# A change to a kernel

A Trainium2 kernel in Tile for eight cores. Each change is traced through the code before it is run; then its result is given, and at the end why.

## The inputs

From the reference program:

~~~python
D_MODEL = 1024
BATCH = 1
SEQ = 1024
DEPTH = 1
CHUNK = 64
EPS = 1e-6
ROPE_THETA = 10000.0
GLA_HEADS = 4
GLA_DK = 64
GLA_DV = 128
GLA_GATE_RANK = 16
GLA_TAU = 16.0
DSA_HEADS = 4
DSA_HEAD_DIM = 128
IDX_HEADS = 4
IDX_DIM = 64
TOPK_MAX = 256
Q_BLOCK = 128
D_FF = 4 * D_MODEL
GLA_QK = GLA_HEADS * GLA_DK
GLA_V = GLA_HEADS * GLA_DV
DSA_Q = DSA_HEADS * DSA_HEAD_DIM
IDX_Q = IDX_HEADS * IDX_DIM
SPLITS = (GLA_QK, GLA_QK, GLA_V, GLA_GATE_RANK, GLA_V, DSA_Q, DSA_HEAD_DIM, DSA_HEAD_DIM, IDX_Q, IDX_DIM, IDX_HEADS)
D_IN = sum(SPLITS)
D_MIX = GLA_V + DSA_Q
kernel_name = 'hymba_gla_dsa_sandwich_block'
_drawn_inputs = setup_float32
def setup_float32(seed: int = 0) -> dict:
    key = jax.random.key(0)
    ks = jax.random.split(key, 16)
    f32 = jnp.float32
    def gain(k, shape):
        return 1.0 + 0.02 * jax.random.normal(k, shape, f32)
    return {
        'x': jax.random.normal(ks[0], (BATCH, SEQ, D_MODEL), f32),
        'norm_mix_pre': gain(ks[1], (DEPTH, D_MODEL)),
        'w_in': jax.random.normal(ks[2], (DEPTH, D_MODEL, D_IN), f32) * D_MODEL ** -0.5,
        'gla_gate_w2': jax.random.normal(ks[3], (DEPTH, GLA_GATE_RANK, GLA_QK), f32) * GLA_GATE_RANK ** -0.5,
        'gla_gate_b': 0.1 * jax.random.normal(ks[4], (DEPTH, GLA_QK), f32),
        'gla_norm_w': gain(ks[5], (DEPTH, GLA_DV)),
        'idx_k_norm_w': gain(ks[6], (DEPTH, IDX_DIM)),
        'idx_k_norm_b': 0.02 * jax.random.normal(ks[7], (DEPTH, IDX_DIM), f32),
        'w_out': jax.random.normal(ks[8], (DEPTH, D_MIX, D_MODEL), f32) * D_MIX ** -0.5,
        'norm_mix_post': gain(ks[9], (DEPTH, D_MODEL)),
        'norm_ffn_pre': gain(ks[10], (DEPTH, D_MODEL)),
        'w_ff1': jax.random.normal(ks[11], (DEPTH, D_MODEL, D_FF), f32) * D_MODEL ** -0.5,
        'w_ff2': jax.random.normal(ks[12], (DEPTH, D_FF, D_MODEL), f32) * D_FF ** -0.5,
        'norm_ffn_post': gain(ks[13], (DEPTH, D_MODEL)),
    }
def setup_float32(seed=0):
    import zlib
    import numpy as np
    out = dict(_drawn_inputs(seed))
    spreads = {}
    factors = {'gla_norm_w': 3.386,
     'idx_k_norm_w': 200.0,
     'idx_k_norm_b': 200.0,
     'norm_mix_post': 10.294,
     'norm_ffn_pre': 43.38,
     'norm_ffn_post': 54.207}
    for name, (base, spread) in spreads.items():
        noise = np.random.default_rng([zlib.crc32(name.encode()), seed]).standard_normal(out[name].shape)
        drawn = base * np.exp(spread * noise) if base else spread * noise
        out[name] = __import__('jax').numpy.asarray(drawn.astype(out[name].dtype))
    for name, factor in factors.items():
        out[name] = (out[name] * factor).astype(out[name].dtype)
    return out
def setup_inputs():
    return {k: jnp.asarray(v).astype(jnp.bfloat16) for k, v in setup_float32(0).items()}
~~~

## The kernel

This version passes the check below.

~~~python
import numpy as np
import ml_dtypes
import concourse.bass as bass
import concourse.tile as tile
from concourse import mybir
BF = mybir.dt.bfloat16
F32 = mybir.dt.float32
I16 = mybir.dt.int16
A = mybir.AluOpType
AF = mybir.ActivationFunctionType
GROUPS = [list(range(8))]
EPS = 1e-6
KTOP = 256.0
NEG = -(2.0 ** 126)
BIG = 2.0 ** 100
def input_shard_spec():
    return {"x": (None, ("core_a", "core_b", "hbm"), None)}
def _tables():
    pos = np.arange(1024, dtype=np.float32)
    def cs(d):
        inv = (np.float32(10000.0) ** (-np.arange(0, d, 2, dtype=np.float32) / np.float32(d))).astype(np.float32)
        ang = (pos[:, None] * inv[None, :]).astype(np.float32)
        return np.cos(ang), np.sin(ang)
    cd, sd = cs(128)
    ci, si = cs(64)
    tab = np.zeros((1024, 210), np.float32)
    tab[:, 0:64], tab[:, 64:128] = cd, sd
    tab[:, 128:160], tab[:, 160:192] = ci, si
    tab[:, 192] = (np.arange(1024) // 64 + 1) * 64
    core = np.arange(1024) // 128
    tab[:, 194:202] = (np.arange(8)[None, :] < core[:, None]).astype(np.float32)
    tri = np.zeros((128, 4, 128), ml_dtypes.bfloat16)
    j, i = np.meshgrid(np.arange(128), np.arange(128), indexing="ij")
    same = (j // 64) == (i // 64)
    tri[:, 0] = (same & (j <= i)) / -16.0
    tri[:, 1] = (same & (j > i)) / -16.0
    tri[:, 2] = (j <= i) / -16.0
    tri[:, 3] = (j > i) / -16.0
    return tab, tri
def kernel(tc, ins, outs):
    nc = tc.nc
    V, S, G, T = nc.vector, nc.scalar, nc.gpsimd, nc.tensor
    out = outs[0]
    tab_np, tri_np = _tables()
    tab_d = nc.inline_tensor(tab_np, name="tabc")
    tri_d = nc.inline_tensor(tri_np.reshape(128, 512), name="tric")
    from contextlib import ExitStack
    with ExitStack() as st:
        wp = st.enter_context(tc.tile_pool(name="wp", bufs=1))
        cp = st.enter_context(tc.tile_pool(name="cp", bufs=1))
        ps = st.enter_context(tc.tile_pool(name="ps", bufs=2, space=bass.MemoryType.PSUM))
        st.enter_context(tc.manual_schedule())
        def psmm(name):
            return ps.tile([128, 512], F32, name=name, tag="b", bufs=8)
        def pstp(name):
            return ps.tile([128, 8, 128], BF, name=name, tag="b", bufs=8)
        def after(inst, *deps):
            for d in deps:
                tc.add_manual_dep(inst.ins, d.ins.name, mybir.DependencyInfo(
                    mybir.DependencyClass.Sync, mybir.DependencyReason.DATA), reason="pace")
        kv = cp.tile([128, 8, 386], BF, name="kv")
        uall = cp.tile([128, 8, 260], BF, name="uall")
        ex1 = ExitStack()
        cc1 = ex1.enter_context(tc.collective(replica_groups=GROUPS, shared_outs=[kv[:]], sems=1, stream="kv"))
        x_sb = cp.tile([128, 1024], BF, name="x_sb")
        nc.sync.dma_start(x_sb[:], ins["x"][0])
        lnw = cp.tile([128, 64], BF, name="lnw")
        lnb = cp.tile([128, 64], BF, name="lnb")
        nrm = cp.tile([16, 128], BF, name="nrm")
        S.dma_start(nrm[0:8, :], ins["norm_mix_pre"][0].rearrange("(k p) -> k p", p=128))
        S.dma_start(nrm[8:16, :], ins["norm_ffn_pre"][0].rearrange("(k p) -> k p", p=128))
        for t, nm in ((lnw, "idx_k_norm_w"), (lnb, "idx_k_norm_b")):
            small = S.dma_start(t[:], ins[nm][0:1, :].broadcast_to([128, 64]))
        w_in = ins["w_in"][0].rearrange("(k p) n -> p k n", p=128)
        w1_d = ins["w_ff1"][0].rearrange("(k p) n -> p k n", p=128)
        w2_d = ins["w_ff2"][0].rearrange("(k p) n -> p k n", p=128)
        wo_d = ins["w_out"][0].rearrange("(k p) n -> p k n", p=128)
        wA = wp.tile([128, 8, 580], BF, name="wA", offset=0)
        wB = wp.tile([128, 8, 512], BF, name="wB", offset=9280)
        wV = wp.tile([128, 8, 512], BF, name="wV", offset=9280 + 8192)
        wL = wp.tile([128, 8, 16], BF, name="wL", offset=9280 + 16384)
        wQ = wp.tile([128, 8, 512], BF, name="wQ", offset=9280 + 16640)
        wR = wp.tile([128, 8, 512], BF, name="wR", offset=9280 + 16640 + 8192)
        o0 = 9280 + 16640 + 16384
        o1 = o0 + 16384
        wo = wp.tile([128, 8, 1024], BF, name="wo", offset=o0)
        w1o = [o1, o1 + 8192, o1 + 16384, o1 + 24576, 0, 8192, o1, o1 + 8192]
        w2o = [o1 + 32768, o1 + 40960, o1 + 49152, o1 + 57344, 16384, 24576, o1 + 32768, o1 + 40960]
        for k0 in range(0, 8, 4):
            nc.sync.dma_start(wA[:, k0:k0 + 4, :], w_in[:, k0:k0 + 4, 2064:2644])
        S.preload_act_table_set("natural_log_exp_and_others")
        pid = S.partition_id()
        tab = cp.tile([128, 210], F32, name="tab")
        S.dma_start(tab[:], tab_d[bass.ds(pid * 128, 128), :])
        nc.sync.dma_start(wL[:], w_in[:, :, 1024:1040])
        tri = cp.tile([128, 4, 128], BF, name="tri")
        w2g = cp.tile([17, 256], BF, name="w2g")
        glw = cp.tile([128, 1], BF, name="glw")
        glf = cp.tile([128, 1], F32, name="glf")
        after(nc.sync.dma_start(wB[:], w_in[:, :, 0:512]), small)
        nc.sync.dma_start(w2g[0:16, :], ins["gla_gate_w2"][0])
        nc.sync.dma_start(w2g[16:17, :], ins["gla_gate_b"][0:1, :])
        nc.sync.dma_start(tri[:], tri_d[:, :].rearrange("p (a b) -> p a b", a=4))
        nc.sync.dma_start(glw[:], ins["gla_norm_w"][0].rearrange("(p a) -> p a", a=1))
        wz = cp.tile([128, 512], BF, name="wz")
        V.memset(wz[:], 0.0)
        ident = cp.tile([128, 128], BF, name="ident")
        ones_b = cp.tile([128, 128], BF, name="ones_b")
        G.memset(ones_b[:], 1.0)
        G.affine_select(ident[:], ones_b[:], [[-1, 128]], base=0, channel_multiplier=1,
                        compare_op=A.is_equal, fill=0.0)
        epsc = cp.tile([128, 1], F32, name="epsc")
        V.memset(epsc[:], EPS)
        bigc = cp.tile([128, 2], F32, name="bigc")
        V.memset(bigc[:, 0:1], -256 * BIG)
        V.memset(bigc[:, 1:2], -BIG)
        lnk = cp.tile([128, 1], F32, name="lnk")
        V.memset(lnk[:], -float(np.log(1024.0)))
        ones_s = cp.tile([128, 1], BF, name="ones_s")
        V.memset(ones_s[:], -1.0 / 16.0)
        glT = cp.tile([17, 128], BF, name="glT")
        V.memset(glT[:], 1.0)
        mine = cp.tile([128, 386], BF, name="mine")
        V.memset(mine[:, 384:386], 1.0)
        junk = cp.tile([128, 1024], BF, name="junk")
        junka = cp.tile([128, 1024], BF, name="junka")
        iot = cp.tile([128, 1024], mybir.dt.int32, name="iot", tag="B4")
        G.iota(iot[:], [[1, 1024]], base=0, channel_multiplier=0)
        qdB = cp.tile([128, 2, 2, 128], BF, name="qdB")
        G.memset(qdB[:], 0.0)
        iqB = cp.tile([128, 2, 2, 128], BF, name="iqB")
        G.memset(iqB[:], 0.0)
        SinB = cp.tile([128, 2, 2, 128], BF, name="SinB")
        G.memset(SinB[:], 0.0)
        Em = [cp.tile([128, 2, 16], F32, name=f"Em{i}") for i in range(2)]
        for e in Em:
            G.memset(e[:], 0.0)
        def warm(dst, n, lhs=None):
            for _ in range(n):
                T.matmul(dst, wz[:, 0:128] if lhs is None else lhs, wz[:], start=True, stop=True)
        def rsq(name, src, scale, bias):
            L = cp.tile([128, 1], F32, name=name + "L")
            S.activation(L[:], src, AF.Ln, scale=scale, bias=bias)
            r = cp.tile([128, 1], F32, name=name)
            S.activation(r[:], L[:], AF.Exp, scale=-0.5)
            return r
        pa = psmm("pa")
        warm(pa[:], 8)
        ssx = cp.tile([128, 1], F32, name="ssx")
        S.activation(junka[:], x_sb[:], AF.Square, accum_out=ssx[:])
        rstd = rsq("rstd", ssx[:], 1.0 / 1024, epsc[:])
        npt = pstp("npt")
        xT_p = pstp("xT_p")
        xT = cp.tile([128, 8, 128], BF, name="xT", tag="X2")
        T.transpose(npt[:, 0, 0:16], nrm[:], ident[0:16, 0:16])
        for k in range(8):
            T.transpose(xT_p[:, k, :], x_sb[:, k * 128:(k + 1) * 128], ident[:])
        nw = cp.tile([128, 16], F32, name="nw")
        V.tensor_copy(nw[:], npt[:, 0, 0:16])
        for hh in range(2):
            V.tensor_tensor(xT[:, hh * 4:hh * 4 + 4, :], xT_p[:, hh * 4:hh * 4 + 4, :],
                            nw[:, hh * 4:hh * 4 + 4].unsqueeze(2).broadcast_to([128, 4, 128]), A.mult)
        lt1 = cp.tile([128, 2, 2, 32], F32, name="lt1")
        lt2 = cp.tile([128, 2, 2, 32], F32, name="lt2")
        lnB = cp.tile([128, 2, 32], F32, name="lnB")
        for a in range(2):
            cb = tab[:, 128 + 32 * a:160 + 32 * a].unsqueeze(1).broadcast_to([128, 2, 32])
            G.tensor_tensor(lt1[:, a], lnw[:].rearrange("p (a d) -> p a d", a=2), cb, A.mult)
            G.tensor_tensor(lt2[:, a], lnb[:].rearrange("p (a d) -> p a d", a=2), cb, A.mult)
        G.tensor_tensor(lnB[:, 0], lt2[:, 0, 0], lt2[:, 1, 1], A.subtract)
        G.tensor_tensor(lnB[:, 1], lt2[:, 0, 1], lt2[:, 1, 0], A.add)
        def rope(eng, name, src, dst, c, s, H, d2, tags=(None, None)):
            t1 = cp.tile([128, H, 2, d2], F32, name=name + "t1", tag=tags[0] or name + "t1")
            t2 = cp.tile([128, H, 2, d2], F32, name=name + "t2", tag=tags[1] or name + "t2")
            cb = c.unsqueeze(1).unsqueeze(1).broadcast_to([128, H, 2, d2])
            sb = s.unsqueeze(1).unsqueeze(1).broadcast_to([128, H, 2, d2])
            eng.tensor_tensor(t1[:], src, cb, A.mult)
            eng.tensor_tensor(t2[:], src, sb, A.mult)
            eng.tensor_tensor(dst[:, :, 0, :], t1[:, :, 0, :], t2[:, :, 1, :], A.subtract)
            eng.tensor_tensor(dst[:, :, 1, :], t1[:, :, 1, :], t2[:, :, 0, :], A.add)
        pb = psmm("pb")
        for k0 in (0, 4):
            for k in range(k0, k0 + 4):
                T.matmul(pb[:, 0:68], xT[:, k, :], wA[:, k, 512:580], start=(k == 0), stop=(k == 7))
            for k in range(k0, k0 + 4):
                T.matmul(pa[:], xT[:, k, :], wA[:, k, 0:512], start=(k == 0), stop=(k == 7))
        ikw = cp.tile([128, 68], F32, name="ikw")
        S.activation(ikw[:], pb[:, 0:68], AF.Identity, scale=rstd[:])
        bst = cp.tile([128, 6], F32, name="bst")
        V.bn_stats(bst[:], ikw[:, 0:64])
        mv = cp.tile([128, 2], F32, name="mv")
        V.bn_aggr(mv[:], bst[:])
        lrs = rsq("lrs", mv[:, 1:2], 1.0, epsc[:])
        tabr = cp.tile([128, 192], F32, name="tabr")
        V.tensor_scalar(tabr[:], tab[:, 0:192], rstd[:], None, A.mult)
        kt1 = cp.tile([128, 2, 32], F32, name="kt1")
        kt2 = cp.tile([128, 2, 32], F32, name="kt2")
        ikv = ikw[:, 0:64].rearrange("p (a d) -> p a d", a=2)
        V.scalar_tensor_tensor(kt1[:], ikv, mv[:, 0:1], lt1[:, 0], A.subtract, A.mult)
        V.scalar_tensor_tensor(kt2[:], ikv, mv[:, 0:1], lt1[:, 1], A.subtract, A.mult)
        ko = cp.tile([128, 2, 32], F32, name="ko")
        V.tensor_tensor(ko[:, 0], kt1[:, 0], kt2[:, 1], A.subtract)
        V.tensor_tensor(ko[:, 1], kt1[:, 1], kt2[:, 0], A.add)
        kr = cp.tile([128, 2, 128], BF, name="kr")
        V.scalar_tensor_tensor(kr[:, 0, :].rearrange("p (c n) -> p c n", c=2),
                               ko[:].rearrange("p a d -> p (a d)").unsqueeze(1).broadcast_to([128, 2, 64]), lrs[:],
                               lnB[:].rearrange("p a d -> p (a d)").unsqueeze(1).broadcast_to([128, 2, 64]), A.mult, A.add)
        rope(V, "dk", pa[:, 0:128].rearrange("p (h a d) -> p h a d", h=1, a=2),
             kr[:, 1, :].rearrange("p (h a d) -> p h a d", h=1, a=2), tabr[:, 0:64], tabr[:, 64:128], 1, 64)
        pl = psmm("pl")
        for k in range(8):
            T.matmul(pl[:, 0:16], xT[:, k, :], wL[:, k, :], start=(k == 0), stop=(k == 7))
        glr = cp.tile([128, 16], BF, name="glr")
        S.activation(glr[:], pl[:, 0:16], AF.Identity, scale=rstd[:])
        S.activation(mine[:, 256:384], pa[:, 128:256], AF.Identity, scale=rstd[:])
        pz = psmm("pz")
        warm(pz[:], 5)
        krT = pstp("krT")
        T.transpose(krT[:, 0, :], kr[:, 0, :], ident[:])
        glT_p = pstp("glT_p")
        T.transpose(glT_p[0:16, 0, :], glr[:], ident[:])
        warm(pz[:], 2)
        T.transpose(krT[:, 1, :], kr[:, 1, :], ident[:])
        S.activation(glT[0:16, :], glT_p[0:16, 0, :], AF.Identity)
        S.activation(mine[:, 0:256], krT[:, 0:2, :].rearrange("p a b -> p (a b)"), AF.Identity)
        (rs1,) = cc1.sems
        inc = cc1.remote_dma_broadcast_einops(kv[:], mine[:], remote_sem=rs1, repeat="R p c -> S p R c")
        cc1.wait_inc(rs1, inc, acquire=[kv[:]])
        ex1.close()
        ex2 = ExitStack()
        cc2 = ex2.enter_context(tc.collective(replica_groups=GROUPS, shared_outs=[uall[:]], sems=1, stream="u"))
        gate = cp.tile([128, 1], F32, name="gate")
        trig = G.memset(gate[:], 0.0)
        chain = [nc.sync.dma_start(wV[:], w_in[:, :, 512:1024])]
        after(chain[0], trig)
        def paced(dst, src):
            d = nc.sync.dma_start(dst, src)
            after(d, chain[-2] if len(chain) > 1 else trig)
            chain.append(d)
        paced(wQ[:], w_in[:, :, 1552:2064])
        paced(wR[:], w_in[:, :, 1040:1552])
        paced(wo[:, 0:4], wo_d[:, 0:4])
        paced(wo[:, 4:8], wo_d[:, 4:8])
        wpost = cp.tile([128, 1024], BF, name="wpost")
        wfpost = cp.tile([128, 1024], BF, name="wfpost")
        nc.sync.dma_start(wpost[:], ins["norm_mix_post"][0:1, :].broadcast_to([128, 1024]))
        nc.sync.dma_start(wfpost[:], ins["norm_ffn_post"][0:1, :].broadcast_to([128, 1024]))
        w1, w2 = [], []
        for g in range(8):
            w1.append(wp.tile([128, 8, 512], BF, name=f"w1_{g}", offset=w1o[g]))
            w2.append(wp.tile([128, 4, 1024], BF, name=f"w2_{g}", offset=w2o[g]))
            paced(w1[g][:], w1_d[:, :, g * 512:(g + 1) * 512])
            paced(w2[g][:], w2_d[:, 4 * g:4 * g + 4, :])
        iq = cp.tile([128, 4, 2, 32], BF, name="iq")
        rope(V, "iq", pa[:, 256:512].rearrange("p (h a d) -> p h a d", h=4, a=2), iq[:], tabr[:, 128:160],
             tabr[:, 160:192], 4, 32, ("M2", "E2"))
        wi = cp.tile([128, 4], F32, name="wi")
        V.tensor_scalar(wi[:], ikw[:, 64:68], 1.0 / 16.0, None, A.mult)
        dg = cp.tile([128, 4, 128], BF, name="dg")
        for h in range(4):
            V.tensor_scalar(dg[:, h, :], ident[:], wi[:, h:h + 1], None, A.mult)
        bias = cp.tile([128, 1024], BF, name="bias", tag="bias")
        V.tensor_scalar(bias[:], iot[:], tab[:, 192:193], NEG, A.is_ge, A.mult)
        tabq = cp.tile([128, 128], F32, name="tabq")
        V.tensor_scalar(tabq[:], tabr[:, 0:128], 128 ** -0.5, None, A.mult)
        rstd8 = cp.tile([128, 1], F32, name="rstd8")
        V.tensor_scalar(rstd8[:], rstd[:], 0.125, None, A.mult)
        warm(pz[:], 3)
        T.matmul(pz[:, 0:256], glT[:], w2g[:], start=True, stop=True)
        iqT_p = pstp("iqT_p")
        iqv = iq[:].rearrange("p h a d -> p (h a d)")
        for pr in range(2):
            T.transpose(iqT_p[:, pr, :], iqv[:, pr * 128:(pr + 1) * 128], ident[:])
        ga = cp.tile([128, 256], F32, name="ga", tag="R2")
        gs = cp.tile([128, 2, 256], BF, name="gs")
        S.activation(ga[:], pz[:, 0:256], AF.Abs)
        S.activation(gs[:, 0], pz[:, 0:256], AF.Relu, scale=-1.0)
        S.activation(ga[:], ga[:], AF.Exp, scale=-1.0)
        S.activation(gs[:, 1], ga[:], AF.Ln, bias=1.0)
        for j in range(2):
            S.activation(iqB[j * 64:j * 64 + 64, :, j, :], iqT_p[j * 64:j * 64 + 64, 0:2, :], AF.Identity)
        pqk = psmm("pqk")
        for k in range(8):
            T.matmul(pqk[:], xT[:, k, :], wB[:, k, :], start=(k == 0), stop=(k == 7))
        cums = [psmm("cum0"), psmm("cum1")]
        for a in (3, 1, 2, 0):
            for i in range(2):
                T.matmul(cums[a // 2][:, (a % 2) * 256:(a % 2) * 256 + 256], tri[:, a, :], gs[:, i], start=(i == 0),
                         stop=(i == 1))
        gq = cp.tile([128, 256], BF, name="gq")
        gk = cp.tile([128, 256], BF, name="gk")
        E = cp.tile([128, 4, 256], BF, name="E")
        Einv = cp.tile([128, 256], BF, name="Einv")
        S.activation(gk[:], pqk[:, 256:512], AF.Identity, scale=rstd[:])
        S.activation(E[:, 3], cums[1][:, 256:512], AF.Exp)
        S.activation(gq[:], pqk[:, 0:256], AF.Identity, scale=rstd8[:])
        prods = cp.tile([128, 5, 256], BF, name="prods", tag="P2")
        G.tensor_tensor(prods[:, 4, :], gk[:], E[:, 3, :], A.mult)
        def heads(name, shape):
            return [cp.tile(shape, BF, name=f"{name}{h}", tag=f"H{h}") for h in range(4)]
        rl = heads("rl", [128, 1024])
        s = cp.tile([128, 1024], BF, name="s")
        sc = [psmm(f"sc{hf}") for hf in range(2)]
        for hf in range(2):
            T.matmul(sc[hf][:], ident[:], bias[:, hf * 512:(hf + 1) * 512], start=True, stop=False)
        def score(i):
            h, hf = i // 2, i % 2
            T.matmul(sc[hf][:], dg[:, h, :], rl[h][:, hf * 512:(hf + 1) * 512], start=False, stop=(h == 3))
        for i in range(8):
            h, hf = i // 2, i % 2
            il = psmm("il")
            T.matmul(il[:], iqB[:, h // 2, h % 2, :], kv[:, hf * 4:hf * 4 + 4, 0:128], start=True, stop=True)
            dst = rl[h][:, hf * 512:(hf + 1) * 512]
            if i in (0, 2, 4, 6):
                S.activation(dst, il[:], AF.Relu)
            else:
                V.tensor_scalar(dst, il[:], 0.0, None, A.max)
            if i >= 3:
                score(i - 3)
        for i in range(5, 8):
            score(i)
        S.activation(s[:, 0:512], sc[0][:], AF.Identity)
        V.tensor_copy(s[:, 512:1024], sc[1][:])
        pv_ = psmm("pv_")
        for k in range(8):
            T.matmul(pv_[:], xT[:, k, :], wV[:, k, :], start=(k == 0), stop=(k == 7))
        gv = cp.tile([128, 512], BF, name="gv")
        S.activation(gv[:], pv_[:], AF.Identity, scale=rstd[:])
        pB = psmm("pB")
        for pr in range(2):
            for i in range(2):
                T.matmul(pB[:, pr:pr + 1], gs[:, i, pr * 128:(pr + 1) * 128], ones_s[:], start=(i == 0), stop=(i == 1))
        Bs = cp.tile([128, 2], F32, name="Bs")
        S.activation(Bs[:], pB[:, 0:2], AF.Identity)
        pu = psmm("pu")
        for h in range(4):
            r, pr = (h % 2) * 64, h // 2
            T.matmul(pu[r:r + 64, pr * 128:pr * 128 + 128], prods[:, 4, h * 64:(h + 1) * 64],
                     gv[:, h * 128:(h + 1) * 128], start=True, stop=True)
        mine2 = cp.tile([128, 260], BF, name="mine2")
        S.activation(mine2[:, 0:256], pu[:, 0:256], AF.Identity)
        G.tensor_copy(mine2[:, 256:258], Bs[:])
        G.tensor_tensor(mine2[:, 258:260], Bs[:], mine2[:, 256:258], A.subtract)
        (rs2,) = cc2.sems
        inc = cc2.remote_dma_broadcast_einops(uall[:], mine2[:], remote_sem=rs2, repeat="R p c -> S p R c")
        cc2.wait_inc(rs2, inc, acquire=[uall[:]])
        ex2.close()
        S.activation(Einv[:], cums[0][:, 0:256], AF.Exp, scale=-1.0)
        S.activation(E[:, 0:2], cums[0][:].rearrange("p (a b) -> p a b", a=2), AF.Exp)
        S.activation(E[:, 2], cums[1][:, 0:256], AF.Exp)
        G.tensor_tensor(prods[:, 0, :], gq[:], E[:, 0, :], A.mult)
        G.tensor_tensor(prods[:, 1, :], gk[:], Einv[:], A.mult)
        G.tensor_tensor(prods[:, 2, :], gk[:], E[:, 1, :], A.mult)
        G.tensor_tensor(prods[:, 3, :], gq[:], E[:, 2, :], A.mult)
        pq = psmm("pq")
        for k in range(8):
            T.matmul(pq[:], xT[:, k, :], wQ[:, k, :], start=(k == 0), stop=(k == 7))
        dqs = cp.tile([128, 4, 2, 64], F32, name="dqs", tag="F2")
        S.activation(dqs[:], pq[:].rearrange("p (h a d) -> p h a d", h=4, a=2), AF.Identity)
        dq = cp.tile([128, 4, 2, 64], BF, name="dq")
        rope(G, "dq", dqs[:], dq[:], tabq[:, 0:64], tabq[:, 64:128], 4, 64, ("D2", "C4"))
        gT_p = pstp("gT_p")
        for a in range(4):
            for pr in range(2):
                T.transpose(gT_p[:, a * 2 + pr, :], prods[:, a, pr * 128:(pr + 1) * 128], ident[:])
        gT = cp.tile([128, 6, 128], BF, name="gT")
        S.activation(gT[:], gT_p[:, 2:8, :], AF.Identity)
        for j in range(2):
            S.activation(qdB[j * 64:j * 64 + 64, :, j, :], gT_p[j * 64:j * 64 + 64, 0:2, :], AF.Identity)
        pat = psmm("pat")
        patv = pat[:].rearrange("p (a h b) -> p a h b", a=2, h=2)
        for pr in range(2):
            T.matmul(patv[:, pr], gT[:, pr, :], qdB[:, pr], start=True, stop=True)
        for pr in range(2):
            T.matmul(patv[0:64, pr, :, 64:128], gT[:, 2 + pr, 0:64], qdB[:, pr, :, 64:128], start=True, stop=True)
        atr = cp.tile([128, 4, 128], BF, name="atr", tag="R1")
        S.activation(atr[:], pat[:].rearrange("p (h b) -> p h b", h=4), AF.Identity)
        pr_ = psmm("pr_")
        for k in range(8):
            T.matmul(pr_[:], xT[:, k, :], wR[:, k, :], start=(k == 0), stop=(k == 7))
        rr = cp.tile([128, 512], F32, name="rr", tag="bias")
        S.activation(rr[:], pr_[:], AF.Identity, scale=rstd[:])
        qT_p = pstp("qT_p")
        dqv = dq[:].rearrange("p h a d -> p h (a d)")
        for h in range(4):
            T.transpose(qT_p[:, h, :], dqv[:, h, :], ident[:])
        se = cp.tile([128, 512], F32, name="se", tag="F2")
        S.activation(se[:], rr[:], AF.Abs)
        lt = tab[:, 194:202]
        Bm = cp.tile([128, 2, 8], F32, name="Bm")
        G.tensor_tensor(Bm[:], uall[:, :, 256:258].rearrange("p r c -> p c r"),
                        uall[:, :, 258:260].rearrange("p r c -> p c r"), A.add)
        ltb = lt.unsqueeze(1).broadcast_to([128, 2, 8])
        G.tensor_tensor(Em[0][:, :, 0:7], Bm[:, :, 1:8], lt[:, 1:8].unsqueeze(1).broadcast_to([128, 2, 7]), A.mult)
        for i, d in enumerate((1, 2, 4)):
            G.tensor_tensor(Em[(i + 1) % 2][:, :, 0:8], Em[i % 2][:, :, 0:8], Em[i % 2][:, :, d:8 + d], A.add)
        Ex = cp.tile([128, 2, 8], F32, name="Ex")
        S.activation(Ex[:], Em[1][:, :, 0:8], AF.Exp)
        Wm = cp.tile([128, 2, 8], F32, name="Wm")
        G.tensor_tensor(Wm[:], Ex[:], ltb, A.mult)
        UW = cp.tile([128, 8, 2, 128], BF, name="UW", tag="C4")
        G.tensor_tensor(UW[:], uall[:, :, 0:256].rearrange("p r (a b) -> p r a b", a=2),
                        Wm[:].rearrange("p a r -> p r a").unsqueeze(3).broadcast_to([128, 8, 2, 128]), A.mult)
        S.activation(se[:], se[:], AF.Exp, scale=-1.0)
        S.activation(se[:], se[:], AF.Ln, bias=1.0)
        mr = cp.tile([128, 512], F32, name="mr", tag="B4")
        S.activation(mr[:], rr[:], AF.Relu, scale=-1.0)
        qT = cp.tile([128, 4, 128], BF, name="qT")
        S.activation(qT[:], qT_p[:, 0:4, :], AF.Identity)
        mb = cp.tile([128, 1024], BF, name="mb", tag="M2")
        mx = cp.tile([128, 4], F32, name="mx")
        dm = cp.tile([128, 4, 128], BF, name="dm")
        rs4 = cp.tile([128, 4], F32, name="rs4")
        lg = heads("lg", [128, 1024])
        pT, sts, pos = [None] * 4, {}, {}
        def logits(h):
            for hf in range(2):
                dl = psmm("dl")
                T.matmul(dl[:], qT[:, h, :], kv[:, hf * 4:hf * 4 + 4, 128:256], start=True, stop=True)
                S.activation(lg[h][:, hf * 512:(hf + 1) * 512], dl[:], AF.Identity)
        def rowmax(h):
            V.tensor_tensor_reduce(junk[:], lg[h][:], mb[:], 1.0, -3.0e38, A.add, A.max, mx[:, h:h + 1])
            V.tensor_scalar(dm[:, h, :], ident[:], mx[:, h:h + 1], -1.0, A.mult, A.mult)
        def qk(h, warm_on=None):
            sts[h] = [ps.tile([128, 4, 128], F32, name=f"st{i}", tag="b", bufs=8) for i in range(2)]
            if warm_on is not None:
                warm(sts[h][0][:].rearrange("p a b -> p (a b)"), 8, warm_on[:, 0:128])
            for i in range(2):
                for c in range(4):
                    T.matmul(sts[h][i][:, c, :], kv[:, i * 4 + c, 128:256], qT[:, h, :], start=(c == 0), stop=False,
                             skip_group_check=True)
        def mask(h):
            for i in range(2):
                for c in range(4):
                    r = i * 4 + c
                    T.matmul(sts[h][i][:, c, :], mb[:, r * 128:(r + 1) * 128], ident[:], start=False, stop=False,
                             skip_group_check=True)
        def expo(h):
            pT[h] = cp.tile([128, 8, 128], BF, name=f"pT{h}", tag=f"H{h}")
            for i in range(2):
                for c in range(4):
                    T.matmul(sts[h][i][:, c, :], ones_b[:], dm[:, h, :], start=False, stop=True, skip_group_check=True)
                S.activation(pT[h][:, i * 4:i * 4 + 4, :], sts[h][i][:], AF.Exp)
        def pv(h):
            pos[h] = psmm("po")
            for r in range(8):
                T.matmul(pos[h][:, 0:129], pT[h][:, r, :], kv[:, r, 256:385], start=(r == 0), stop=(r == 7))
        def norm(h):
            V.reciprocal(rs4[:, h:h + 1], pos[h][:, 128:129])
            V.tensor_scalar(mix[:, 512 + h * 128:512 + (h + 1) * 128], pos[h][:, 0:128], rs4[:, h:h + 1], None, A.mult)
        for h in range(4):
            logits(h)
        atm = cp.tile([128, 4, 128], BF, name="atm")
        G.affine_select(atm[:], atr[:], [[0, 4], [1, 128]], base=0, channel_multiplier=-1, compare_op=A.is_ge, fill=0.0)
        G.tensor_tensor(se[:], se[:], mr[:], A.add)
        S.activation(se[:], se[:], AF.Exp, scale=-1.0)
        sr = cp.tile([128, 4, 128], BF, name="sr")
        G.tensor_tensor(sr[:], rr[:].rearrange("p (h b) -> p h b", h=4), se[:].rearrange("p (h b) -> p h b", h=4), A.mult)
        G.tensor_copy(glf[:], glw[:])
        pS = psmm("pS")
        for r in range(8):
            T.matmul(pS[:, 0:256], ident[:], UW[:, r, :, :], start=(r == 0), stop=(r == 7))
        for j in range(2):
            S.activation(SinB[j * 64:j * 64 + 64, :, j, :],
                         pS[j * 64:j * 64 + 64, 0:256].rearrange("p (a b) -> p a b", a=2), AF.Identity)
        pg = psmm("pg")
        for pr in range(2):
            for j in range(2):
                h = pr * 2 + j
                T.matmul(pg[:, h * 128:(h + 1) * 128], atm[:, h, :], gv[:, h * 128:(h + 1) * 128],
                         start=(h == 0), stop=False, skip_group_check=True)
            T.matmul(pg[:, pr * 256:pr * 256 + 256], gT[:, 4 + pr, :], SinB[:, pr], start=False, stop=True,
                     skip_group_check=True)
        gss = cp.tile([128, 4], F32, name="gss")
        for h in range(4):
            S.activation(junka[:, 0:128], pg[:, h * 128:(h + 1) * 128], AF.Square, accum_out=gss[:, h:h + 1])
        gL = cp.tile([128, 4], F32, name="gL")
        S.activation(gL[:], gss[:], AF.Ln, scale=1.0 / 128, bias=epsc[:])
        grs = cp.tile([128, 4], F32, name="grs")
        S.activation(grs[:], gL[:], AF.Exp, scale=-0.5)
        og = cp.tile([128, 4, 128], BF, name="og", tag="R1")
        for h in range(4):
            S.activation(og[:, h, :], pg[:, h * 128:(h + 1) * 128], AF.Identity, scale=grs[:, h:h + 1])
        mix = cp.tile([128, 1024], BF, name="mix", tag="P2")
        G.tensor_tensor(mix[:, 0:512].rearrange("p (h b) -> p h b", h=4), og[:], sr[:], A.mult)
        mixT = cp.tile([128, 8, 128], BF, name="mixT", tag="X2")
        cnt = cp.tile([128, 1], F32, name="cnt")
        V.tensor_scalar(junk[:], s[:], 0.0, 0.0, A.is_ge, A.add, accum_out=cnt[:])
        neg = cp.tile([128, 1], F32, name="neg")
        V.tensor_scalar(neg[:], cnt[:], KTOP, None, A.is_lt)
        sig = cp.tile([128, 1], F32, name="sig")
        V.tensor_scalar(sig[:], neg[:], -2.0, 1.0, A.mult, A.add)
        kk = cp.tile([128, 1], F32, name="kk")
        V.tensor_scalar(kk[:], neg[:], 513.0, KTOP, A.mult, A.add)
        s2 = cp.tile([128, 1024], BF, name="s2", tag="E2")
        V.tensor_scalar(s2[:], s[:], sig[:], None, A.mult)
        cand = cp.tile([128, 1], I16, name="cand")
        V.memset(cand[:], 1 << 14)
        dd = cp.tile([128, 1], F32, name="dd")
        for b in range(14, -1, -1):
            V.tensor_scalar(junk[:], s2[:], cand[:].bitcast(BF), 0.0, A.is_ge, A.add, accum_out=cnt[:])
            V.tensor_scalar(dd[:], cnt[:], kk[:], float(1 << b), A.is_ge, A.mult)
            off = -float(1 << (b - 1)) if b else -1.0
            V.scalar_tensor_tensor(cand[:], dd[:], off, cand[:], A.add, A.add)
        thr = cp.tile([128, 1], F32, name="thr")
        V.tensor_scalar(thr[:], cand[:].bitcast(BF), sig[:], NEG / 2, A.mult, A.max)
        sg = cp.tile([128, 1024], BF, name="sg")
        nthr = cp.tile([128, 1], F32, name="nthr")
        V.tensor_scalar(nthr[:], thr[:], -1.0, None, A.mult)
        sgn = cp.tile([128, 1], F32, name="sgn")
        S.activation(sg[:], s[:], AF.Sign, bias=nthr[:], accum_out=sgn[:])
        eq = cp.tile([128, 1024], BF, name="eq", tag="D2")
        V.tensor_scalar(eq[:], s[:], thr[:], BIG, A.is_equal, A.mult)
        sgb = cp.tile([128, 1], F32, name="sgb")
        S.activation(sgb[:], sgn[:], AF.Identity, scale=-BIG / 2, bias=bigc[:, 0:1])
        S.activation(mb[:], sg[:], AF.Identity, scale=BIG, bias=bigc[:, 1:2])
        pre = cp.tile([128, 1024], F32, name="pre", tag="B4")
        V.tensor_tensor_scan(pre[:], eq[:], eq[:], 0.0, A.add, A.bypass)
        lim = cp.tile([128, 1], F32, name="lim")
        V.tensor_scalar(lim[:], pre[:, 1023:1024], 0.5, sgb[:], A.mult, A.add)
        inc_ = cp.tile([128, 1024], BF, name="inc_", tag="E2")
        V.scalar_tensor_tensor(inc_[:], pre[:], lim[:], eq[:], A.is_le, A.mult)
        V.tensor_tensor(mb[:], mb[:], inc_[:], A.add)
        qk(0, eq)
        qk(1)
        qk(2)
        mgT = pstp("mgT")
        for k in range(4):
            T.transpose(mgT[:, k, :], mix[:, k * 128:(k + 1) * 128], ident[:])
        S.activation(mixT[:, 0:4, :], mgT[:, 0:4, :], AF.Identity, scale=glf[:])
        qk(3)
        pms = {}
        def wout(n, ks):
            for k in ks:
                T.matmul(pms[n][:], mixT[:, k, :], wo[:, k, n * 512:(n + 1) * 512], start=(k == 0), stop=(k == 7),
                         skip_group_check=True)
        rowmax(0)
        rowmax(1)
        rowmax(2)
        rowmax(3)
        mask(0)
        mask(1)
        expo(0)
        mask(2)
        expo(1)
        mask(3)
        pv(0)
        expo(2)
        pv(1)
        pms[0] = psmm("pm0")
        pms[1] = psmm("pm1")
        wout(0, range(2))
        expo(3)
        pv(2)
        norm(0)
        norm(1)
        norm(2)
        wout(0, range(2, 4))
        pv(3)
        norm(3)
        mdT = pstp("mdT")
        for k in range(3):
            T.transpose(mdT[:, k, :], mix[:, 512 + k * 128:512 + (k + 1) * 128], ident[:])
        S.activation(mixT[:, 4:7, :], mdT[:, 0:3, :], AF.Identity)
        wout(1, range(2))
        md3 = pstp("md3")
        T.transpose(md3[:, 0, :], mix[:, 896:1024], ident[:])
        V.tensor_copy(mixT[:, 7, :], md3[:, 0, :])
        wout(1, range(2, 4))
        wout(0, range(4, 7))
        wout(1, range(4, 7))
        wout(0, range(7, 8))
        wout(1, range(7, 8))
        mb0 = cp.tile([128, 1], F32, name="mb0")
        mss = cp.tile([128, 2], F32, name="mss")
        S.activation(junka[:, 0:512], pms[0][:], AF.Square, accum_out=mss[:, 0:1])
        S.activation(mb0[:], mss[:, 0:1], AF.Identity, scale=1.0 / 1024, bias=epsc[:])
        S.activation(junka[:, 512:1024], pms[1][:], AF.Square, accum_out=mss[:, 1:2])
        mrs = rsq("mrs", mss[:, 1:2], 1.0 / 1024, mb0[:])
        pw = cp.tile([128, 1024], F32, name="pw", tag="C4")
        x1 = cp.tile([128, 1024], F32, name="x1", tag="B4")
        x1b = cp.tile([128, 1024], BF, name="x1b", tag="D2")
        for n in range(2):
            sl = slice(n * 512, (n + 1) * 512)
            V.tensor_tensor(pw[:, sl], pms[n][:], wpost[:, sl], A.mult)
        pfs = [psmm(f"pf{n}")[:] for n in range(2)]
        hT_p = [pstp(f"hT_p{n}") for n in range(2)]
        hT = cp.tile([128, 8, 128], BF, name="hT", tag="F2")
        for n in range(2):
            sl = slice(n * 512, (n + 1) * 512)
            warm(pfs[1], (6, 2)[n])
            V.scalar_tensor_tensor(x1b[:, sl], pw[:, sl], mrs[:], x_sb[:, sl], A.mult, A.add)
            for k in range(4 * n, 4 * n + 4):
                T.transpose(hT_p[n][:, k % 4, :], x1b[:, k * 128:(k + 1) * 128], ident[:])
        for n in range(2):
            V.tensor_tensor(hT[:, n * 4:n * 4 + 4, :], hT_p[n][:, 0:4, :],
                            nw[:, 8 + n * 4:8 + n * 4 + 4].unsqueeze(2).broadcast_to([128, 4, 128]), A.mult)
        warm(pfs[1], 2)
        V.scalar_tensor_tensor(x1[:], pw[:], mrs[:], x_sb[:], A.mult, A.add)
        ss1 = cp.tile([128, 1], F32, name="ss1")
        S.activation(junka[:], x1b[:], AF.Square, accum_out=ss1[:])
        L1 = cp.tile([128, 1], F32, name="L1")
        S.activation(L1[:], ss1[:], AF.Ln, scale=1.0 / 1024, bias=epsc[:])
        r4 = cp.tile([128, 1], F32, name="r4")
        S.activation(r4[:], L1[:], AF.Exp, scale=-2.0, bias=lnk[:])
        nL1 = cp.tile([128, 1], F32, name="nL1")
        S.activation(nL1[:], L1[:], AF.Identity, scale=-1.0)
        ya = wp.tile([128, 2, 8, 512], BF, name="ya", offset=o0)
        fT = heads("fT", [128, 8, 128])
        fr = [cp.tile([128, 512], BF, name=f"fr{i}", tag=f"R{i+1}") for i in range(2)]
        for gg in range(9):
            if gg < 8:
                p1 = psmm("p1")
                for c in range(4):
                    for k in range(8):
                        T.matmul(p1[:, c * 128:(c + 1) * 128], w1[gg][:, k, c * 128:(c + 1) * 128], hT[:, k, :],
                                 start=(k == 0), stop=(k == 7))
                f = fr[gg % 2]
                S.activation(f[:], p1[:], AF.Relu)
                V.tensor_tensor(fT[gg // 2][:, (gg % 2) * 4:(gg % 2) * 4 + 4, :], f[:].rearrange("p (a b) -> p a b", a=4),
                                f[:].rearrange("p (a b) -> p a b", a=4), A.mult)
            if gg > 0:
                q = gg - 1
                for n in range(2):
                    for c in range(4):
                        T.matmul(pfs[n], fT[q // 2][:, (q % 2) * 4 + c, :], w2[q][:, c, n * 512:(n + 1) * 512],
                                 start=(q == 0 and c == 0), stop=(q == 7 and c == 3))
        fss = cp.tile([128, 2], F32, name="fss")
        fb0 = cp.tile([128, 1], F32, name="fb0")
        S.activation(junka[:, 0:512], pfs[0], AF.Square, accum_out=fss[:, 0:1])
        S.activation(fb0[:], fss[:, 0:1], AF.Identity, scale=r4[:], bias=epsc[:])
        S.activation(junka[:, 512:1024], pfs[1], AF.Square, accum_out=fss[:, 1:2])
        fL = cp.tile([128, 1], F32, name="fL")
        S.activation(fL[:], fss[:, 1:2], AF.Ln, scale=r4[:], bias=fb0[:])
        frs = cp.tile([128, 1], F32, name="frs")
        S.activation(frs[:], fL[:], AF.Exp, scale=-0.5, bias=nL1[:])
        fw = cp.tile([128, 1024], F32, name="fw", tag="C4")
        yo = cp.tile([128, 1024], BF, name="yo", tag="E2")
        for n in range(2):
            sl = slice(n * 512, (n + 1) * 512)
            V.tensor_tensor(fw[:, sl], pfs[n], wfpost[:, sl], A.mult)
        ov = out[0].rearrange("(r p) c -> p r c", p=128)
        ex3 = ExitStack()
        cc3 = ex3.enter_context(tc.collective(replica_groups=GROUPS, shared_outs=[ya[:]], sems=2, stream="y"))
        for n in range(2):
            sl = slice(n * 512, (n + 1) * 512)
            V.scalar_tensor_tensor(yo[:, sl], fw[:, sl], frs[:], x1[:, sl], A.mult, A.add)
            inc = cc3.remote_dma_broadcast_einops(ya[:, n], yo[:, sl], remote_sem=cc3.sems[n], repeat="R p c -> S p R c")
            cc3.wait_inc(cc3.sems[n], inc, acquire=[ya[:, n]])
        ex3.close()
        for n in range(2):
            for q in range(2):
                (nc.sync if q % 2 == 0 else nc.scalar).dma_start(ov[:, 4 * q:4 * q + 4, n * 512:(n + 1) * 512],
                                                                 ya[:, n, 4 * q:4 * q + 4, :])
~~~

## The check

Each version is built for the chip and then run in the instruction-level simulator with its race detector on. The run must end, and the outputs must be finite and agree with the reference within bounds. A version can fail by a data race, a semaphore race, a deadlock, NaN or inf, wrong values, a read of memory that it has not written, or a refusal by the build. The simulator fills memory that was never written with NaN and refuses most reads of bytes that still belong to an earlier tile. Tile gives a tile its slot at its first write; tiles of one tag take their slots in the order in which the code first writes them, while other ready work may be reordered; a deadlock over slots is found when the kernel is built.

## Change 1, to the kernel above

~~~diff
--- before.py
+++ after.py
@@ -3,6 +3,7 @@
 import concourse.bass as bass
 import concourse.tile as tile
 from concourse import mybir
+from concourse.libnrt import PhysicalAddress, get_dma_mask_from_physical, logical_to_physical_core_id
 BF = mybir.dt.bfloat16
 F32 = mybir.dt.float32
 I16 = mybir.dt.int16
@@ -453,37 +454,6 @@
         atm = cp.tile([128, 4, 128], BF, name="atm")
         G.affine_select(atm[:], atr[:], [[0, 4], [1, 128]], base=0, channel_multiplier=-1, compare_op=A.is_ge, fill=0.0)
         G.tensor_tensor(se[:], se[:], mr[:], A.add)
-        S.activation(se[:], se[:], AF.Exp, scale=-1.0)
-        sr = cp.tile([128, 4, 128], BF, name="sr")
-        G.tensor_tensor(sr[:], rr[:].rearrange("p (h b) -> p h b", h=4), se[:].rearrange("p (h b) -> p h b", h=4), A.mult)
-        G.tensor_copy(glf[:], glw[:])
-        pS = psmm("pS")
-        for r in range(8):
-            T.matmul(pS[:, 0:256], ident[:], UW[:, r, :, :], start=(r == 0), stop=(r == 7))
-        for j in range(2):
-            S.activation(SinB[j * 64:j * 64 + 64, :, j, :],
-                         pS[j * 64:j * 64 + 64, 0:256].rearrange("p (a b) -> p a b", a=2), AF.Identity)
-        pg = psmm("pg")
-        for pr in range(2):
-            for j in range(2):
-                h = pr * 2 + j
-                T.matmul(pg[:, h * 128:(h + 1) * 128], atm[:, h, :], gv[:, h * 128:(h + 1) * 128],
-                         start=(h == 0), stop=False, skip_group_check=True)
-            T.matmul(pg[:, pr * 256:pr * 256 + 256], gT[:, 4 + pr, :], SinB[:, pr], start=False, stop=True,
-                     skip_group_check=True)
-        gss = cp.tile([128, 4], F32, name="gss")
-        for h in range(4):
-            S.activation(junka[:, 0:128], pg[:, h * 128:(h + 1) * 128], AF.Square, accum_out=gss[:, h:h + 1])
-        gL = cp.tile([128, 4], F32, name="gL")
-        S.activation(gL[:], gss[:], AF.Ln, scale=1.0 / 128, bias=epsc[:])
-        grs = cp.tile([128, 4], F32, name="grs")
-        S.activation(grs[:], gL[:], AF.Exp, scale=-0.5)
-        og = cp.tile([128, 4, 128], BF, name="og", tag="R1")
-        for h in range(4):
-            S.activation(og[:, h, :], pg[:, h * 128:(h + 1) * 128], AF.Identity, scale=grs[:, h:h + 1])
-        mix = cp.tile([128, 1024], BF, name="mix", tag="P2")
-        G.tensor_tensor(mix[:, 0:512].rearrange("p (h b) -> p h b", h=4), og[:], sr[:], A.mult)
-        mixT = cp.tile([128, 8, 128], BF, name="mixT", tag="X2")
         cnt = cp.tile([128, 1], F32, name="cnt")
         V.tensor_scalar(junk[:], s[:], 0.0, 0.0, A.is_ge, A.add, accum_out=cnt[:])
         neg = cp.tile([128, 1], F32, name="neg")
@@ -521,48 +491,77 @@
         inc_ = cp.tile([128, 1024], BF, name="inc_", tag="E2")
         V.scalar_tensor_tensor(inc_[:], pre[:], lim[:], eq[:], A.is_le, A.mult)
         V.tensor_tensor(mb[:], mb[:], inc_[:], A.add)
+        pS = psmm("pS")
+        for r in range(8):
+            T.matmul(pS[:, 0:256], ident[:], UW[:, r, :, :], start=(r == 0), stop=(r == 7))
         qk(0, eq)
         qk(1)
         qk(2)
+        S.activation(se[:], se[:], AF.Exp, scale=-1.0)
+        sr = cp.tile([128, 4, 128], BF, name="sr")
+        G.tensor_tensor(sr[:], rr[:].rearrange("p (h b) -> p h b", h=4), se[:].rearrange("p (h b) -> p h b", h=4), A.mult)
+        G.tensor_copy(glf[:], glw[:])
+        for j in range(2):
+            S.activation(SinB[j * 64:j * 64 + 64, :, j, :],
+                         pS[j * 64:j * 64 + 64, 0:256].rearrange("p (a b) -> p a b", a=2), AF.Identity)
+        pg = psmm("pg")
+        for pr in range(2):
+            for j in range(2):
+                h = pr * 2 + j
+                T.matmul(pg[:, h * 128:(h + 1) * 128], atm[:, h, :], gv[:, h * 128:(h + 1) * 128],
+                         start=(h == 0), stop=False, skip_group_check=True)
+            T.matmul(pg[:, pr * 256:pr * 256 + 256], gT[:, 4 + pr, :], SinB[:, pr], start=False, stop=True,
+                     skip_group_check=True)
+        gss = cp.tile([128, 4], F32, name="gss")
+        for h in range(4):
+            S.activation(junka[:, 0:128], pg[:, h * 128:(h + 1) * 128], AF.Square, accum_out=gss[:, h:h + 1])
+        gL = cp.tile([128, 4], F32, name="gL")
+        S.activation(gL[:], gss[:], AF.Ln, scale=1.0 / 128, bias=epsc[:])
+        grs = cp.tile([128, 4], F32, name="grs")
+        S.activation(grs[:], gL[:], AF.Exp, scale=-0.5)
+        og = cp.tile([128, 4, 128], BF, name="og", tag="R1")
+        for h in range(4):
+            S.activation(og[:, h, :], pg[:, h * 128:(h + 1) * 128], AF.Identity, scale=grs[:, h:h + 1])
+        mix = cp.tile([128, 1024], BF, name="mix", tag="P2")
+        G.tensor_tensor(mix[:, 0:512].rearrange("p (h b) -> p h b", h=4), og[:], sr[:], A.mult)
+        mixT = cp.tile([128, 8, 128], BF, name="mixT", tag="X2")
+        pms = {}
+        def wout(n, ks):
+            for k in ks:
+                T.matmul(pms[n][:], mixT[:, k, :], wo[:, k, n * 512:(n + 1) * 512], start=(k == 0), stop=(k == 7),
+                         skip_group_check=True)
+        for h in range(4):
+            rowmax(h)
+        mask(0)
+        mask(1)
+        expo(0)
+        mask(2)
+        expo(1)
         mgT = pstp("mgT")
         for k in range(4):
             T.transpose(mgT[:, k, :], mix[:, k * 128:(k + 1) * 128], ident[:])
         S.activation(mixT[:, 0:4, :], mgT[:, 0:4, :], AF.Identity, scale=glf[:])
         qk(3)
-        pms = {}
-        def wout(n, ks):
-            for k in ks:
-                T.matmul(pms[n][:], mixT[:, k, :], wo[:, k, n * 512:(n + 1) * 512], start=(k == 0), stop=(k == 7),
-                         skip_group_check=True)
-        rowmax(0)
-        rowmax(1)
-        rowmax(2)
-        rowmax(3)
-        mask(0)
-        mask(1)
-        expo(0)
-        mask(2)
-        expo(1)
-        mask(3)
         pv(0)
         expo(2)
+        mask(3)
         pv(1)
         pms[0] = psmm("pm0")
         pms[1] = psmm("pm1")
-        wout(0, range(2))
+        wout(0, range(4))
         expo(3)
-        pv(2)
         norm(0)
         norm(1)
+        pv(2)
         norm(2)
-        wout(0, range(2, 4))
+        wout(1, range(3))
         pv(3)
         norm(3)
         mdT = pstp("mdT")
         for k in range(3):
             T.transpose(mdT[:, k, :], mix[:, 512 + k * 128:512 + (k + 1) * 128], ident[:])
         S.activation(mixT[:, 4:7, :], mdT[:, 0:3, :], AF.Identity)
-        wout(1, range(2))
+        wout(1, range(3, 4))
         md3 = pstp("md3")
         T.transpose(md3[:, 0, :], mix[:, 896:1024], ident[:])
         V.tensor_copy(mixT[:, 7, :], md3[:, 0, :])
@@ -645,8 +644,17 @@
         for n in range(2):
             sl = slice(n * 512, (n + 1) * 512)
             V.scalar_tensor_tensor(yo[:, sl], fw[:, sl], frs[:], x1[:, sl], A.mult, A.add)
-            inc = cc3.remote_dma_broadcast_einops(ya[:, n], yo[:, sl], remote_sem=cc3.sems[n], repeat="R p c -> S p R c")
-            cc3.wait_inc(cc3.sems[n], inc, acquire=[ya[:, n]])
+        for arm in tc.SwitchCoreId([mybir.EngineType.Pool], n=256):
+            rank = arm.logical % 8
+            phys = [logical_to_physical_core_id(arm.logical - rank + q, arm.node_id_4, trn_type="TRN2") for q in range(8)]
+            masks = [get_dma_mask_from_physical(p, phys[0]) for p in phys]
+            root = PhysicalAddress.from_phys(phys[0], node_id=arm.node_id_4)
+            for n in range(2):
+                cc3.remote_dma(ya[:, n, rank, :], yo[:, n * 512:(n + 1) * 512], remote_sem=cc3.sems[n], pid=root.pnc,
+                               routing_id=root.rid, dma_engine_mask=masks[rank])
+            if rank == 0:
+                for n in range(2):
+                    cc3.wait_inc(cc3.sems[n], sum(bin(m).count("1") for m in masks), acquire=[ya[:, n]])
         ex3.close()
         for n in range(2):
             for q in range(2):
~~~

### Trace

1. The diff in order.
 - An import of three core-id helpers.
 - The GLA tail (`se` Exp, `sr`, `glf`, `pS`, `SinB`, `pg`, `gss`, `og`, `mix`, `mixT`) leaves its place before the threshold search.
 - It returns later: the `pS` matmuls before `qk(0, eq)`, the rest after `qk(2)`. Tags b, R1, P2, X2.
 - `wout` and `rowmax` move; the `mgT` transposes and `qk(3)` come after `expo(1)`, and `mask(3)` after `expo(2)`.
 - `wout` calls are re-split: `wout(0, range(4))`, `wout(1, range(3))`, `wout(1, range(3, 4))`. The norms move around `pv(2)`.
 - The final broadcast of `yo` becomes a per-core `remote_dma` to `phys[0]`, with a wait only where `rank == 0`.

2. Moved names: are they defined before use? `se`, `mr` and `rr` are written above. `G.tensor_tensor(se[:], se[:], mr[:], A.add)` stays before the search, so `mr` (tag B4) has its last read before `pre` takes that slot. `rr` holds tag "bias", which nothing later takes. `se` holds F2 until `hT`, written far below. `UW` holds C4 until `pw`; its reader `pS` comes earlier. These tag successions hold.

3. Other tags. `atr` (R1) is read by `atm` before `og` is written. `prods` (P2) has its last reads at the `gT_p` transposes, before `mix`. `xT` (X2) is last read at `pr_`, before `mixT`. `pT0` takes H0 from `lg0`, whose last read is `rowmax(0)`, now directly before the masks. `norm` names `mix`, and its first call is after the tile is made. No stale name is found.

4. Does the PSUM tag with 8 slots deadlock? After the eight `dl` tiles, each released by a ScalarE copy, the order of first writes is: `pS`, st0 twice, st1 twice, st2 twice (7), `pg` (8), `mgT` (9), st3 twice, po0, po1, pm0, pm1, po2, po3, `mdT`, `md3`. The ninth can take the slot of `pS`; the two `SinB` copies release it before. st3 can take st0's pair, released by the Exp in `expo(0)`, queued before. po0 and po1 can take st1's pair after `expo(1)`. pm0 and pm1 can take st2's pair after `expo(2)`. po2 can take `pg`, read last by `og`, and po3 can take `mgT`. `mdT` and `md3` can take st3's pair after `expo(3)`. Every release stands earlier in the code than the need, so no cycle forms.

5. Is each attention chain complete? For head 2: `qk(2)`, `mask(2)`, `expo(2)`, `pv(2)`. For head 3: `qk(3)` after `mgT`, then `mask(3)`, then `expo(3)`, then `pv(3)`. In each st bank only c=0 of `qk` has start=True, and the pages give zero-region clearing over the bank; c=1 to 3 overwrite on cleared bits, as the Trainium skill's PSUM page allows for disjoint columns. The later mask and `ones_b` matmuls add. Order within a bank is kept.

6. `pg`: h=0 starts, h=1 to 3 find clear bits and overwrite, and the `SinB` matmuls add. The order in the moved block is unchanged. `qk(0, eq)` warms st0 with `eq`, written before; the c=0 start then clears the bank. Closed.

7. Now the `wout` counts. Each output half needs k=0..7 exactly once. For n=0: `wout(0, range(4))` gives 0 to 3; the surviving lines `wout(0, range(4, 7))` and `wout(0, range(7, 8))` give 4 to 7. Eight in all.
 For n=1: `wout(1, range(3))` gives 0, 1, 2 and `wout(1, range(3, 4))` gives 3. The hunk ends on `V.tensor_copy(mixT[:, 7, :], md3[:, 0, :])`. The next line of the earlier kernel is `wout(1, range(2, 4))`, which no hunk removes. Is it perhaps swallowed by the hunk? The header says 48 old lines; counting from `inc_` to that `tensor_copy` gives 48. The following hunk starts at 645 old and 644 new; the offset of -30 at 521/491 plus the +29 of this hunk is -1, which agrees. The line remains.

8. The n=1 sequence is thus k = 0, 1, 2, 3, 2, 3, 4, 5, 6, 7: ten matmuls. Only k=0 has `start`, so the second k=2 and k=3 find their bits set and add. `pms[1]` receives mix columns 256 to 511 (GLA heads 2 and 3) times `wo[:, 2:4, 512:1024]` twice.

9. Is that visible? `og` is normalised to unit rms and scaled by `glf` near 3.4 and by `sr`, so these heads form a large share of the row. `pms[1]` goes into `mss` and `pw`; the root-mean-square norm divides both halves by a changed sum, and does not undo a doubled part. `wpost` near 10 makes this branch dominate `x_sb` in `x1`. `x1b` feeds the FFN too, so every column is off, well beyond rounding. Nothing overflows. The values are finite.

10. The exchange. Each core sends `yo` halves into `ya[:, n, rank, :]` on core 0 of its group; core 0 waits for the sum of set bits of eight masks per semaphore, one semaphore per half. `sems=2` matches n=0,1. The slice per rank is 512 elements, as is the `yo` slice. No two ranks share a destination. The handshake inside `remote_dma` is not printed.

11. Ranks 1 to 7: the store of `ya` to `ov` stands outside the switch, so do these cores read bytes no one sent? `ya` lies at `o0`, 2*8*512*2 = 16384 bytes, exactly over `wo`; on those cores it still holds `wo` weights. `shared_outs=[ya[:]]` declares the buffer on every core, yet whether the simulator counts that as written, and which cores' output is compared, is not in the printed lines. This is a real risk of a refused read, but it cannot be settled here.

12. Weighing. Step 8 is certain on every schedule and core: two contraction blocks are summed twice into one half of the output projection, with nothing to raise an error. The unsent `ya` on ranks 1 to 7 is possible as an earlier stop, and would otherwise be wrong data as well. Slots, tags and order show no cycle. The forecast is a run that ends with finite but wrong outputs, with a refused read of `ya` as the next likeliest end.

Verdict before the run: it gives wrong values (chance of passing: 3 in 100).

### Result

The version read memory that it had not written, or went out of bounds.

~~~text
concourse.bass_interp.WorkerFailure: Worker process crashed during simulation: 2 (exit code 1), 5 (exit code 1), 7 (exit code 1), 8 (exit code 1)
Worker 2 raised RuntimeError: Attempt to read data for sbuf tensor ya_962 (id: 166) accessed memory that's potentially conflicting with
- wo_125 (line 87, id: 18)
(The other workers' errors are in this exception's `raised`, and on stderr.)
~~~

## Trying a fix

Step 11 found it: worker 2 reads `ya_962` (id 166), unsent outside root, over `wo_125` (line 87, id 18). The stores must run only where `rank == 0` announces arrivals. Steps 7 and 8 found the second slip: `wout(1, range(2, 4))` repeats blocks 2 and 3.

~~~diff
--- before.py
+++ after.py
@@ -566,5 +566,4 @@
         T.transpose(md3[:, 0, :], mix[:, 896:1024], ident[:])
         V.tensor_copy(mixT[:, 7, :], md3[:, 0, :])
-        wout(1, range(2, 4))
         wout(0, range(4, 7))
         wout(1, range(4, 7))
@@ -656,7 +655,5 @@
                 for n in range(2):
                     cc3.wait_inc(cc3.sems[n], sum(bin(m).count("1") for m in masks), acquire=[ya[:, n]])
+                    for q in range(2):
+                        G.dma_start(ov[:, 4 * q:4 * q + 4, n * 512:(n + 1) * 512], ya[:, n, 4 * q:4 * q + 4, :])
         ex3.close()
-        for n in range(2):
-            for q in range(2):
-                (nc.sync if q % 2 == 0 else nc.scalar).dma_start(ov[:, 4 * q:4 * q + 4, n * 512:(n + 1) * 512],
-                                                                 ya[:, n, 4 * q:4 * q + 4, :])
~~~

Only the root now reads `ya`, and each store depends on its own arm's count for that half. Both halves of `wout` get blocks 0 to 7 once. The stores use the Pool queue because the switch names Pool alone. The main risk is a check that wants the output from all eight cores; the announced mask counts and reads before `ex3.close()` are smaller risks. Chance of passing: 57 in 100.

The patched version passed the check.

The run confirms that both repairs together pass; neither was tested alone, and the patched version was not run on a chip. It removes both faults and keeps the gather and the reordering. It gives up the `nc.sync` and `nc.scalar` queues for the stores, and the copy of the output that ranks 1 to 7 wrote. "The stores must run only where `rank == 0`" is too strong: sending `yo` to every core would also fill `ya`.

## Why change 1 failed

The rule comes from the stated check, which refuses "most reads of bytes that still belong to an earlier tile". `wait_inc` orders later reads of `ya` but writes nothing. Before the change the broadcasts from all eight cores filled every core's `ya`.

The second rule is that each contraction block enters an accumulation group once; before the change `wout(1, range(2))` and `wout(1, range(2, 4))` shared blocks 0 to 3.

On a chip the stale read would put old weights into `out` on ranks 1 to 7. That their `out` is not compared is inferred from the pass.

The trace in hindsight. Step 11 reached the cause: "on those cores it still holds `wo` weights". It then left the matter as "cannot be settled here", asking whether `shared_outs=[ya[:]]` might count as a write. The printed lines show that the only writes of `ya` go to `root`, while the stores run on all ranks; the message, which names four workers, settles that the declaration does not count as a write.

Step 12 therefore ranked wrongly. It put a fault seen only when outputs are compared above a refusal that stops the run earlier. That refusal follows for every rank but 0 on every schedule, so "possible" was too weak. Which core's output is compared does not matter to the refusal.

Steps 7 and 8 hold: the surviving `wout(1, range(2, 4))` adds k=2 and k=3 twice, ten matmuls for n=1. The patched version lacks that line. The numerical effect in step 9 was not tested, since the failing run stopped at the refused read and the patch mended both faults at once.

Step 4 misorders two first writes: `pm1` is first written by `wout(1, range(3))`, after `pv(2)` has written `po2`, so the order is pm0, po2, pm1, po3. Its conclusion stands, since `po2` can take the other slot of st2's pair and `pm1` the slot of `pg`, both released earlier in the code.

To carry over. When an all-core broadcast becomes sends to one root, check every later read of the receive buffer that still runs on all cores, and who writes those bytes on the non-root ranks. A read the simulator refuses is met before any comparison of outputs.
